# A change to a kernel

A Trainium2 kernel in raw Bass. Each change is traced through the code before it is run; then its result is given, and at the end why.

## The inputs

From the reference program:

~~~python
D_MODEL = 1024
BATCH = 1
SEQ = 256
DEPTH = 1
N_META = 16
CONV_DIM = 512
CONV_WIDTH = 31
N_HEADS = 8
QK_NOPE_DIM = 64
QK_ROPE_DIM = 32
QK_HEAD_DIM = QK_NOPE_DIM + QK_ROPE_DIM
V_HEAD_DIM = 64
Q_LORA_RANK = 256
KV_LORA_RANK = 128
ROPE_THETA = 10000.0
Q_BLOCK = 128
N_BRANCHES = 2
N_EXPERTS = 32
TOP_K = 4
D_FF = 1024
SWIGLU_LIMIT = 7.0
SWIGLU_ALPHA = 1.702
MOE_BLOCK = 256
NORM_EPS = 1e-6
NEG_INF = -1e30
COLS_CONV = 2 * CONV_DIM
COLS_Q = Q_LORA_RANK
COLS_KV = KV_LORA_RANK + QK_ROPE_DIM
COLS_GATE = N_BRANCHES * D_MODEL
IN_COLS = COLS_CONV + COLS_Q + COLS_KV + COLS_GATE
SPLITS = (COLS_CONV, COLS_CONV + COLS_Q, COLS_CONV + COLS_Q + COLS_KV)
kernel_name = 'hybrid_meta_conv_mla_moe_layer'
_drawn_inputs = setup_inputs
def setup_inputs(seed: int = 0) -> dict:
    key = jax.random.key(seed)
    ks = jax.random.split(key, 32)
    f32 = jnp.float32
    def w(k, shape, fan_in):
        return jax.random.normal(k, shape, f32) * (fan_in ** -0.5)
    def gain(k, shape):
        return 1.0 + 0.02 * jax.random.normal(k, shape, f32)
    def bias(k, shape, s=0.02):
        return s * jax.random.normal(k, shape, f32)
    Dp = DEPTH
    return {
        'x': jax.random.normal(ks[0], (BATCH, SEQ, D_MODEL), f32),
        'meta_tokens': jax.random.normal(ks[1], (N_META, D_MODEL), f32),
        'attn_norm_w': gain(ks[2], (Dp, D_MODEL)),
        'w_in': w(ks[3], (Dp, D_MODEL, IN_COLS), D_MODEL),
        'conv_dw_w': w(ks[4], (Dp, CONV_WIDTH, CONV_DIM), CONV_WIDTH),
        'conv_dw_b': bias(ks[5], (Dp, CONV_DIM)),
        'conv_ln_w': gain(ks[6], (Dp, CONV_DIM)),
        'conv_ln_b': bias(ks[7], (Dp, CONV_DIM)),
        'conv_pw2_w': w(ks[8], (Dp, CONV_DIM, D_MODEL), CONV_DIM),
        'q_a_norm_w': gain(ks[9], (Dp, Q_LORA_RANK)),
        'w_q_b': w(ks[10], (Dp, Q_LORA_RANK, N_HEADS * QK_HEAD_DIM), Q_LORA_RANK),
        'kv_a_norm_w': gain(ks[11], (Dp, KV_LORA_RANK)),
        'w_kv_b': w(ks[12], (Dp, KV_LORA_RANK, N_HEADS * (QK_NOPE_DIM + V_HEAD_DIM)), KV_LORA_RANK),
        'q_norm_w': gain(ks[13], (Dp, QK_HEAD_DIM)),
        'k_norm_w': gain(ks[14], (Dp, QK_HEAD_DIM)),
        'w_o_mla': w(ks[15], (Dp, N_HEADS * V_HEAD_DIM, D_MODEL), N_HEADS * V_HEAD_DIM),
        'gate_b': bias(ks[16], (Dp, COLS_GATE)),
        'w_out': w(ks[17], (Dp, D_MODEL, D_MODEL), D_MODEL),
        'ffn_norm_w': gain(ks[18], (Dp, D_MODEL)),
        'router_w': w(ks[19], (Dp, D_MODEL, N_EXPERTS), D_MODEL),
        'router_b': bias(ks[20], (Dp, N_EXPERTS), 0.01),
        'w_gate_up': w(ks[21], (Dp, N_EXPERTS, D_MODEL, 2 * D_FF), D_MODEL),
        'b_gate_up': bias(ks[22], (Dp, N_EXPERTS, 2 * D_FF)),
        'w_down': w(ks[23], (Dp, N_EXPERTS, D_FF, D_MODEL), D_FF),
        'b_down': bias(ks[24], (Dp, N_EXPERTS, D_MODEL)),
    }
def setup_inputs(seed=0):
    import zlib
    import numpy as np
    out = dict(_drawn_inputs(seed))
    spreads = {}
    factors = {'kv_a_norm_w': 3.008,
     'q_norm_w': 4.393,
     'k_norm_w': 3.296,
     'gate_b': 3.162,
     'b_gate_up': 5.309,
     'b_down': 6.093}
    for name, (base, spread) in spreads.items():
        noise = np.random.default_rng([zlib.crc32(name.encode()), seed]).standard_normal(out[name].shape)
        drawn = base * np.exp(spread * noise) if base else spread * noise
        out[name] = __import__('jax').numpy.asarray(drawn.astype(out[name].dtype))
    for name, factor in factors.items():
        out[name] = (out[name] * factor).astype(out[name].dtype)
    return out
~~~

## The kernel

This version passes the check below. Parts that the changes do not touch are left out, as marked.

~~~python
from contextlib import ExitStack
import numpy as np
import concourse.bass as bass
from concourse import mybir
F32 = mybir.dt.float32
BF16 = mybir.dt.bfloat16
I32 = mybir.dt.int32
U32 = mybir.dt.uint32
ALU = mybir.AluOpType
ACT = mybir.ActivationFunctionType
AX_X = mybir.AxisListType.X
P = 128
D = 1024
KD = D // P
SEQ = 256
# ... lines 16 to 18 left out
CT = CONV // P
TAPS = 31
PAD = TAPS - 1 - META
H = 8
NOPE, ROPE, VD = 64, 32, 64
# ... lines 24 to 29 left out
E = 32
TOPK = 4
FF = 1024
SLOTS = 64
EXTRA = SEQ * TOPK // SLOTS
GC, GR = 4, 2
DC, DR = 2, 4
PER, RING10 = GC + DC, 10
ROUND = 5
SIDE = [0, 1, 0, 1, 2]
# ... lines 40 to 43 left out
C_ID, C_ONE, C_TRI, C_MASK, C_IOTA, C_RK, C_RQ, C_SEL, C_END = 0, 128, 256, 384, 656, 913, 1009, 1073, 1105
R_ATTN, R_DWB, R_LNW, R_LNB, R_QA, R_KVA, R_GB, R_FFN, R_END = 0, 8, 12, 16, 20, 22, 23, 39, 47
def constants():
# ... lines 47 to 53 left out
    half = ROPE // 2
    inv = np.float32(10000.0) ** (-np.arange(half, dtype=np.float32) / np.float32(half))
    for col, first in [(C_RK, 0), (C_RK + 32, 128), (C_RK + 64, 256), (C_RQ, META), (C_RQ + 32, META + 128)]:
# ... lines 57 to 64 left out
def bank_plan():
    plan, turns = {}, [[] for _ in range(8)]
    def add(job, bank, release, value):
        plan[job] = (bank, len(turns[bank]), (release, value))
        turns[bank].append(job)
# ... lines 70 to 75 left out
    order = [("q", "squares", 2)]
# ... lines 77 to 102 left out
        add(("ht",) + job, 7, "hT_ready" if i < 4 else "hT_last", i + 1 if i < 4 else 1)
    add(("lg", 0), 5, "logits_ready", 1)
    add(("rank", 0), 5, "rank_ready", 1)
# ... lines 106 to 124 stand in the diff
    with ctx:
        named = {}
        def sem(name):
            named[name] = ctx.enter_context(nc.semaphore(name))
            return named[name]
        GU, DN, W = 16384, 8192, 12248
        arena = ctx.enter_context(nc.sbuf_tensor("arena", [P, 2 * GU + DN + W], F32))
        psum = ctx.enter_context(nc.psum_tensor("psum", [P, 8, 512], F32))
        def words(at, n):
            return arena[:, at:at + n]
# ... lines 135 to 137 left out
        CHUNK = 4096
        slot_at = [A0 + CHUNK, A0 + 2 * CHUNK, A0, A0 + 3 * CHUNK, D0, D0 + CHUNK] + [B0 + CHUNK * c for c in range(4)]
        slot_gu = [grid(at, GR, 2 * FF) for at in slot_at]
        slot_dn = [grid(at, DR, D) for at in slot_at]
        RING = 6
        win = [grid(A0 + 2048 * s, KD, 256) for s in range(RING)]
        at = A0 + 2048 * RING
# ... lines 145 to 162 left out
        at = B0 + 8192
# ... lines 164 to 171 left out
        at = W0 + C_END
# ... lines 173 to 175 left out
        WB = at
# ... lines 177 to 181 left out
        tmp = words(at, 2304)
        prob = grid(at, 2, L); at += 2 * L
        sm = grid(at, 2, L); at += 2 * L
        probT = words(at, 4 * 5 * P).rearrange("p (b h k) -> p b h k", b=2, h=2); at += 4 * 5 * P
        assert at <= W0 + W
        idle = words(WB, SEQ)
        hT = grid(WB, KD, P)
# ... lines 189 to 195 stand in the diff
        ph_first = grid(at, 2, SLOTS); at += 2 * SLOTS
        tk = words(at, 512); at += 512
        def half_words(at):
# ... lines 199 to 212 stand in the diff
        g_s = words(at, 512); at += 512
        aT = grid(at, 4, P); at += 512
        a_s = words(at, 512); at += 512
# ... lines 216 to 221 stand in the diff
        def cols(i, n):
            return small[:, i:i + n]
        ssx, rsx, knc, qnc, knr, qnr, hs = cols(0, 3), cols(3, 3), cols(6, 1), cols(7, 1), cols(8, 32), cols(40, 32), \
# ... lines 225 to 232 left out
        rankp, gate, maskt = (cols(i, 64).rearrange("p (t e) -> p t e", t=2) for i in (128, 192, 256))
        ovf = cols(320, 16)
        ove, ovb = cols(336, 16).bitcast(I32), cols(352, 16).bitcast(I32)
        bank_full = [sem(f"bank_full{b}") for b in range(8)]
        dve_step, act_step, pool_step = sem("dve_step"), sem("act_step"), sem("pool_step")
        in_ident, in_const, in_attn, in_rows, in_cols = (sem(n) for n in ("in_ident", "in_const", "in_attn", "in_rows", "in_cols"))
        in_x = [sem(f"in_x{t}") for t in range(3)]
        in_win = [sem(f"in_win{s}") for s in range(RING)]
# ... lines 241 to 246 stand in the diff
                     "kraw_ready qraw_ready ksq_ready qsq_ready khvar_ready khroot_ready qhvar_ready qhroot_ready k_ready q_ready "
                     "kT_ready qT_ready max_ready exp_ready prob_ready probT_ready gT_ready gates_ready oT_ready conv_step "
# ... lines 249 to 255 stand in the diff
        S = type("Semaphores", (), named)
        block = ctx.enter_context(nc.Block())
        TR = [P, P, META]
        pieces = ["kv", "q"] + [("c", j) for j in range(CT)] + [("g", j) for j in range(8)]
        win_parts = {"kv": [(0, COL_KV, KVL + ROPE)], "q": [(0, COL_Q, QL)]}
        win_parts.update({("c", j): [(0, P * j, P), (P, CONV + P * j, P)] for j in range(CT)})
        win_parts.update({("g", j): [(0, COL_G + 256 * j, 256)] for j in range(8)})
        piece_at = {name: (i % RING, 16 * sum(len(win_parts[pieces[k]]) for k in range(i % RING, i + 1, RING)))
# ... lines 264 to 274 left out
        def _(sp):
            sp.dma_start(xpos[0:META, 2, :], x[2 * P - META:SEQ, :]).then_inc(in_x[2], 16)
            sp.dma_start(xpos[0:META, 0, :], a["meta_tokens"]).then_inc(in_x[0], 16)
            sp.dma_start(xpos[META:P, 0, :], x[0:P - META, :]).then_inc(in_x[0], 16)
            sp.dma_start(xpos[:, 1, :], x[P - META:2 * P - META, :]).then_inc(in_x[1], 16)
            def load_win(i):
                slot, name = i % RING, pieces[i]
                if i >= RING:
                    sp.wait_ge(*piece_used[pieces[i - RING]])
                src = w_in.rearrange("(k p) c -> p k c", p=P)
                for to, frm, n in win_parts[name]:
                    sp.dma_start(win[slot][:, :, to:to + n], src[:, :, frm:frm + n]).then_inc(in_win[slot], 16)
            for i in range(2):
                load_win(i)
            sp.dma_start(const[:, P:C_END], a["const"][:, P:C_END]).then_inc(in_const, 16)
            for i in range(2, 4):
                load_win(i)
            sp.dma_start(wkvb, a["w_kv_b"][0]).then_inc(in_wkvb, 16)
            sp.dma_start(wqb, a["w_q_b"][0].rearrange("(k p) c -> p k c", p=P)).then_inc(in_wqb, 16)
            for i in range(4, 10):
                load_win(i)
            sp.dma_start(wo, a["w_o_mla"][0].rearrange("(k p) c -> p k c", p=P)).then_inc(in_wo, 16)
            sp.dma_start(pw2, a["conv_pw2_w"][0].rearrange("(k p) c -> p k c", p=P)).then_inc(in_pw2, 16)
            for i in range(10, len(pieces)):
                load_win(i)
            def load(e, piece, slot):
                w = weights_gu if piece < GC else weights_dn
                src = w[e:e + 1] if isinstance(e, int) else w[bass.ds(e, 1)]
                if piece < GC:
                    src = src[:, piece * GR * P:(piece + 1) * GR * P, :]
                    if isinstance(e, int) and e == 0:
                        src = src.rearrange("a (j p) f -> p (a j) f", j=GR)
                    else:
                        src = src.rearrange("a (p j) f -> p (a j) f", j=GR)
                else:
                    h = piece - GC
                    src = src[:, h * DR * P:(h + 1) * DR * P, :].rearrange("a (p j) f -> p (a j) f", j=DR)
                to = slot_gu[slot] if piece < GC else slot_dn[slot]
                sp.dma_start(to, src).then_inc(in_slot[slot], 16)
            def load_last():
                src = weights_dn[E - 1, DR * P:2 * DR * P, :].rearrange("(p j) f -> p j f", j=DR)
                slot = (E * PER - 1) % RING10
                for j in range(DR):
                    sp.dma_start(slot_dn[slot][:, j, :], src[:, j, :]).then_inc(in_last[j], 16)
            def load_piece(k):
                load(*piece_number(k), k % RING10)
            sp.wait_ge(*piece_used["g", 3])
            load_piece(0)
            sp.wait_ge(*piece_used["g", 5])
            load_piece(1)
            sp.wait_ge(S.oT_ready, 4)
# ... lines 326 to 328 left out
            for t in range(2):
                sp.dma_start(h1[:, t, :], x[t * P:(t + 1) * P, :]).then_inc(in_res, 16)
            sp.dma_start(rwt, a["router_w"][0].rearrange("(k p) e -> p k e", p=P)).then_inc(in_router, 16)
            sp.dma_start(router_bias, a["router_b"][0].partition_broadcast(P)).then_inc(in_router, 16)
            for k in (2, 3):
                load_piece(k)
            sp.wait_ge(S.ymix_ready, 4)
            load_piece(4)
            sp.wait_ge(S.mix_ready, 4)
            for k in (5, 6, 7):
                load_piece(k)
# ... lines 340 to 354 stand in the diff
                with sp.Fori(0, count) as j:
# ... lines 356 to 364 stand in the diff
        @block.gpsimd
        def _(pool):
# ... lines 367 to 382 left out
            nc.gpsimd.memset(probT[:, :, :, 0:2 * P], 0.0).then_inc(S.zero_clear, 1)
            pool.wait_ge(S.oT_ready, 4)
# ... lines 385 to 395 stand in the diff
            def fill(job):
                bank, turn, _ = plan[job]
                if turn:
                    release, value = plan[turns[bank][turn - 1]][2]
                    pe.wait_ge(named[release], value)
                return psum[:, bank, :]
            def filled(job, ins):
                ins.then_inc(bank_full[plan[job][0]], 1)
# ... lines 404 to 424 left out
            def project(b, piece, c0, m, n0, n):
                slot, value = piece_at[piece]
                pe.wait_ge(in_win[slot], value)
# ... lines 428 to 504 left out
            def gate_tile(s, first, last):
                b = fill(("gate", s)) if first == 0 else psum[:, plan["gate", s][0], :]
                slot, value = piece_at["g", s // 2]
# ... lines 508 to 565 left out
            def total(t, c):
                return psum[:, 2 * t + c, :]
# ... lines 568 to 576 left out
            def turn_state(part):
                t, c, n = part
                pe.wait_ge(S.h1_ready, OUT_PARTS.index(part) + 1)
# ... lines 580 to 586 left out
            def router(t, first, last):
                if first == 0:
                    pe.wait_ge(S.router_ready, 1)
                    fill(("lg", t))
                for k in range(first, last):
                    ins = mm(small_bank[:, LG[t]:LG[t] + E], hT[:, k, :], rwt[:, k, :], start=(t == 0 and k == 0),
                             stop=(k == KD - 1), skip_group_check=True)
                if last == KD:
                    filled(("lg", t), ins)
            def residual(t, c):
                mm(total(t, c), ident, h1[:, t, c * 512:(c + 1) * 512], start=True, stop=False, skip_group_check=True)
            project_out(OUT_PARTS[0], 0, KD)
            project_out(OUT_PARTS[1], 0, KD)
            project_out(OUT_PARTS[2], 0, 2)
            turn_state(OUT_PARTS[0])
            project_out(OUT_PARTS[2], 2, 5)
            turn_state(OUT_PARTS[1])
            project_out(OUT_PARTS[2], 5, KD)
            pe.wait_ge(S.hT_ready, 2)
            router(0, 0, KD)
# ... lines 607 to 613 left out
            filled(("rank", 0), mm(small_bank[:, RANK + E:RANK + 2 * E], ones, maskt[:, 0, :], start=False, stop=False,
                                   skip_group_check=True))
# ... lines 616 to 619 left out
            project_out(OUT_PARTS[4], 4, KD)
            pe.wait_ge(S.hT_ready, 4)
            router(1, 4, 6)
            def gather_first(t):
                pe.wait_ge(S.place_ready, t + 1)
                for k in range(KD):
                    last = mm(psum[:, 6, k * SLOTS:(k + 1) * SLOTS], h1[:, t, k * P:(k + 1) * P],
# ... lines 627 to 632 stand in the diff
            pe.wait_ge(S.mask_ready, 2)
# ... lines 634 to 650 stand in the diff
                pe.wait_ge(S.split_ready, 2 * GC)
                pe.wait_ge(S.sT_ready, n)
                for k in range(KD):
                    for t in range(2):
                        for part in range(3):
                            last = mm(X[:, k * SLOTS:(k + 1) * SLOTS], xn3[:, t, part, k * P:(k + 1) * P],
                                      ph[i][:, t, :], start=(t == 0 and part == 0), stop=(t == 1 and part == 2))
                last.then_inc(S.gathered, 1)
            def turn(n, i):
                pe.wait_ge(S.xe_ready, n + 1)
                pe.wait_ge(S.built, n + 1)
# ... lines 662 to 706 stand in the diff
                        pe.wait_ge(in_slot[slot], loads)
                    for j in range(DR):
                        if h and in_pieces:
# ... lines 710 to 716 stand in the diff
                pe.wait_ge(S.y_ready, n + 1)
                for t in range(2):
                    for c in range(2):
                        last = mm(total(t, c), sT[i][64 * c:64 * c + 64, t, :], y_s[64 * c:64 * c + 64, :],
                                  start=False, stop=False, skip_group_check=True)
                    last.then_inc(S.scattered if t else S.scattered0, 1)
            def landed(k, more=0):
                return k % RING10, 16 * (k // RING10 + 1) + more
            def gu_of(n, more=0):
                return [landed(gate_up_piece(n, c), more) for c in range(GC)]
            def dn_of(n, more=0):
# ... lines 728 to 762 stand in the diff
            with pe.If(count > 0):
                with pe.Fori(0, count) as j:
# ... lines 765 to 774 stand in the diff
            f = nc.scalar.activation
            def full(job):
                bank, turn, _ = plan[job]
                act.wait_ge(bank_full[bank], turn + 1)
                return psum[:, bank, :]
# ... lines 780 to 785 left out
            act.dma_start(ident, a["const"][:, C_ID:C_ID + P]).then_inc(in_ident, 16)
# ... lines 787 to 795 left out
            for i, t in enumerate((2, 0, 1)):
# ... lines 797 to 800 left out
                f(rsx[:, t:t + 1], ssx[:, t:t + 1], ACT.Sqrt, scale=1.0 / D, bias=eps).then_inc(S.xroot_ready, 1)
# ... lines 802 to 811 left out
            nc.scalar.copy(kpeT, full("kpe")[:, 0:L]).then_inc(S.kpe_ready, 1)
            b = full("par")
            nc.scalar.copy(par[:, R_DWB:R_END], b[:, R_DWB:R_END])
            nc.scalar.copy(dw, b[:, 128:128 + TAPS * CT]).then_inc(S.par_ready, 1)
# ... lines 816 to 818 left out
            def conv_gate(j):
                if j >= 2:
                    act.wait_ge(S.convin_ready, j - 1)
                f(sig[:, j % 2, :], full(("cg", j))[:, 0:L], ACT.Sigmoid).then_inc(S.csig_ready, 1)
# ... lines 823 to 829 left out
            for t in range(3):
                for c in range(2):
# ... lines 832 to 835 left out
                    nc.scalar.copy(v_heads, b[:, :, NOPE:NOPE + VD]).then_inc(S.v_ready, 1)
# ... lines 837 to 900 left out
            def square_sum(part):
                t, c, n = OUT_PARTS[part]
                act.wait_ge(S.h1_ready, part + 1)
                f(squares[:, 0:n], h1[:, t, c:c + n], ACT.Square, accum_out=ssq[:, part:part + 1]).then_inc(S.ssq_ready, 1)
            def turned_in(part):
                t, c, n = OUT_PARTS[part]
                b = full(("ht",) + OUT_PARTS[part])[:, 0:n]
                nc.scalar.copy(hT[:, c // P:(c + n) // P, :], b.rearrange("p (k n) -> p k n", n=P)).then_inc(S.hT_ready, 1)
            def root(t, part):
                act.wait_ge(S.ssq_ready, part + 1)
# ... lines 911 to 927 left out
            for t in range(2):
                act.wait_ge(S.bound_ready, t + 1)
                y = tk[:, E * t:E * (t + 1)]
                f(y, y, ACT.Exp, bias=tk[:, 124 + t:125 + t]).then_inc(S.exp_done, 1)
            def high_part(m):
                t, c = m // GC, m % GC
                f(xn3[:, t, 0, 256 * c:256 * (c + 1)].rearrange("p (j q) -> p j q", j=GR),
                  h1[:, t, 256 * c:256 * (c + 1)].rearrange("p (q j) -> p j q", j=GR), ACT.Copy, scale=rsh[:, t:t + 1]
                  ).then_inc(S.hi_ready, 1)
            def middle_part(m):
                t, c = m // GC, m % GC
                act.wait_ge(S.remains_ready, m + 1)
                nc.scalar.copy(xn3[:, t, 1, 256 * c:256 * (c + 1)], remains[:, m % 2, :]).then_inc(S.mid_ready, 1)
# ... lines 941 to 947 left out
            X, Y = psum[:, 6, :], psum[:, 7, :]
            def turned_out(n, i):
                act.wait_ge(S.turned, n + 1)
                nc.scalar.copy(sT[i], X[:, 0:2 * P].rearrange("p (t s) -> p t s", t=2)).then_inc(S.sT_ready, 1)
            def sigmoid(n):
                act.wait_ge(S.g_ready, n + 1)
                f(sg, g_s, ACT.Sigmoid, scale=ALPHA).then_inc(S.sg_ready, 1)
            def act_out(n):
                act.wait_ge(S.aT_done, n + 1)
                nc.scalar.copy(aT, Y.rearrange("p (c s) -> p c s", c=4)).then_inc(S.aT_ready, 1)
            def result_out(n, last_act=None):
# ... lines 959 to 980 stand in the diff
            act.wait_ge(S.overflow_ready, 1)
            count = act.value_load(ovni[0:1, :], min_val=0, max_val=EXTRA)
            with act.If(count > 0):
                with act.Fori(0, count) as j:
                    n = j + E
                    turned_out(n, 0)
                    sigmoid(n)
                    act_out(n)
                    act.wait_ge(S.used, PER * n + PER)
                    result_out(n)
# ... lines 991 to 996 stand in the diff
            tt, ts, stt = nc.vector.tensor_tensor, nc.vector.tensor_scalar, nc.vector.scalar_tensor_tensor
            def link(ins):
# ... lines 999 to 1001 left out
            def full(job):
                bank, turn, _ = plan[job]
                dve.wait_ge(bank_full[bank], turn + 1)
                return psum[:, bank, :]
            def scaled(i, t):
# ... lines 1007 to 1009 left out
                for c in range(parts):
                    part = xpos[0:r, t, c * D // parts:(c + 1) * D // parts]
                    ts(part, part, rsx[0:r, t:t + 1], None, ALU.mult).then_inc(S.xs_ready, 1)
            def turned_in(job):
# ... lines 1014 to 1017 left out
                tt(hnT[:, 4 * c:4 * c + n, t * P:t * P + r], b, w, ALU.mult).then_inc(S.hn_ready, 1)
            scaled(0, 2)
            nc.vector.tensor_copy(par[:, R_ATTN:R_ATTN + KD], full("pa")[:, 0:KD]).then_inc(S.pa_ready, 1)
# ... lines 1021 to 1027 left out
            def conv_in(j):
                b = full(("ca", j))
                dve.wait_ge(S.csig_ready, j + 1)
                tt(hc[:, j, PAD:], b[:, 0:L], sig[:, j % 2, :], ALU.mult).then_inc(S.convin_ready, 1)
# ... lines 1032 to 1048 left out
            ts(rsb, full("ssk")[:, 0:L], 1.0 / KVL, EPS, ALU.mult, ALU.add).then_inc(S.lvar_ready, 1)
            ts(rsb2, full("ssq")[:, 0:SEQ], 1.0 / QL, EPS, ALU.mult, ALU.add).then_inc(S.lvar_ready, 1)
# ... lines 1051 to 1063 left out
            def rotary(y, tiles, nr, rope, sq_ready):
                n, half = tiles * H, ROPE // 2
# ... lines 1066 to 1074 left out
                part = [tmp[:, (2 + i) * n * half:(3 + i) * n * half].rearrange("p (t h d) -> p t h d", t=tiles, h=H)
# ... lines 1076 to 1107 left out
            for s in range(2 * H):
                h, t = s // 2, s % 2
                b = full(("s", s))
                first = C_MASK + (P if t == 0 else 0)
# ... lines 1112 to 1141 left out
            tt(acc, acc, rsb2.unsqueeze(1).to_broadcast([P, CT, SEQ]), ALU.mult).then_inc(S.lny_ready, 1)
            attention_mix(2)
            attention_mix(3)
            dve.wait_ge(S.ymix_ready, 4)
# ... lines 1146 to 1162 left out
            def out_part(i):
                t, c, n = OUT_PARTS[i]
                y = h1[:, t, c:c + n]
                tt(y, full(("ho",) + OUT_PARTS[i])[:, 0:n], y, ALU.add).then_inc(S.h1_ready, 1)
            def rest_of(to, part, add):
                dve.wait_ge(S.ssq_ready, part + 1)
# ... lines 1169 to 1189 left out
            def gates(t):
# ... lines 1191 to 1194 left out
                ts(gate[:, t, :], gate[:, t, :], inv4[:, t:t + 1], None, ALU.mult).then_inc(S.gate_ready, 1)
            def columns(base):
                return iota[:, 1:1 + SLOTS] if isinstance(base, int) else iota[:, bass.ds(base, SLOTS)]
            def build_rows(e, i, t, base):
                col = slice(e, e + 1) if isinstance(e, int) else bass.ds(e, 1)
                return ts(ph[i][:, t, :], columns(base), rankp[:, t, col], None, ALU.is_equal)
# ... lines 1201 to 1239 stand in the diff
            out_part(1)
            out_part(2)
            link(rest_of(1, 2, EPS))
# ... lines 1243 to 1245 left out
            first = SIDE[-1]
# ... lines 1247 to 1250 left out
            nc.vector.tensor_copy(hT[:, 6:8, :], full(("ht",) + OUT_PARTS[4])[:, 0:2 * P].rearrange("p (k n) -> p k n", k=2)
                                  ).then_inc(S.hT_last, 1)
            scores_of(1)
            bounds(1)
# ... lines 1255 to 1269 stand in the diff
                if m >= 2:
                    dve.wait_ge(S.split_ready, m - 1)
                stt(remains[:, m % 2, :].rearrange("p (j q) -> p j q", j=GR),
                    h1[:, t, 256 * c:256 * (c + 1)].rearrange("p (q j) -> p j q", j=GR), rsh[:, t:t + 1],
                    xn3[:, t, 0, 256 * c:256 * (c + 1)].rearrange("p (j q) -> p j q", j=GR), ALU.mult, ALU.subtract
                    ).then_inc(S.remains_ready, 1)
            def low_part(m):
                t, c = m // GC, m % GC
                dve.wait_ge(S.mid_ready, m + 1)
                tt(xn3[:, t, 2, 256 * c:256 * (c + 1)], remains[:, m % 2, :], xn3[:, t, 1, 256 * c:256 * (c + 1)],
                   ALU.subtract).then_inc(S.split_ready, 1)
# ... lines 1281 to 1288 left out
            dve.wait_ge(S.cnt_ready, 1)
# ... lines 1290 to 1300 left out
            link(tt(turns1, turns1, turns2, ALU.add))
            link(ts(turns2, turns1, float(SLOTS), float(SLOTS + 1), ALU.mult, ALU.add))
            link(stt(ovf, turns1, -32.0, ovf, ALU.mult, ALU.add))
            nc.vector.tensor_copy(ove, ovf)
            nc.vector.tensor_copy(ovb, turns2)
            nc.vector.tensor_copy(ovni, ovn).then_inc(S.overflow_ready, 1)
# ... lines 1307 to 1329 stand in the diff
def kernel(**inputs):
    import concourse.bacc as bacc
    from concourse.bass_utils import run_bass_kernel_spmd
# ... lines 1333 to 1341 left out
~~~

## The check

Each version is built for the chip and then run in the instruction-level simulator with its race detector on. The run must end, and the outputs must be finite and agree with the reference within bounds. A version can fail by a data race, a semaphore race, a deadlock, NaN or inf, wrong values, a read of memory that it has not written, or a refusal by the build. The simulator fills memory that was never written with NaN and refuses most reads of bytes that still belong to an earlier tile.

## Change 1, to the kernel above

~~~diff
--- before.py
+++ after.py
@@ -106,19 +106,19 @@
     add(("lg", 1), 5, "logits_ready", 2)
     add(("rank", 1), 5, "rank_ready", 2)
     add("cnt", 7, "cnt_ready", 1)
-    add("gt", 7, "gateT_ready", 1)
     return plan, turns
 def gate_up_piece(n, c):
+    if n == E - 1:
+        return PER * n + c
     return PER * n - 2 + c if n else c
 def down_piece(n, h):
-    return PER * n + 8 + h if n < E - 1 else PER * E - 2 + h
+    if n >= E - 2:
+        return PER * n + 4 + h
+    return PER * n + 8 + h
+ORDER = {gate_up_piece(n, c): (n, c) for n in range(E) for c in range(GC)}
+ORDER.update({down_piece(n, h): (n, GC + h) for n in range(E) for h in range(DC)})
 def piece_number(k):
-    if k < GC:
-        return 0, k
-    if k >= PER * E - 2:
-        return E - 1, GC + k - (PER * E - 2)
-    n, off = (k + 2) // PER, (k + 2) % PER
-    return (n, off) if off < GC else (n - 1, off)
+    return ORDER[k]
 def layer(nc, a, out):
     plan, turns = bank_plan()
     ctx = ExitStack()
@@ -189,7 +189,7 @@
         mixT = grid(WB + 1024, KD, SEQ)
         h1 = grid(WB + 3072, 2, D)
         at = WB + 5248
-        bdown = words(at, D); at += D
+        at += D
         biasgu = words(at, FF); at += FF
         ov_s = words(at, 320)
         rwt = grid(at, KD, E); at += KD * E
@@ -199,14 +199,14 @@
             return words(at, 64).bitcast(BF16).rearrange("p (t s) -> p t s", t=2)
         wp = [grid(at, 2, P), grid(WB + 5248, 2, P), grid(at + 256, 2, P)]; at += 512
         ph = [half_words(at), half_words(WB + 5120), half_words(at + 64)]; at += 128
-        pick = [words(at, 64), words(WB + 5184, 64), words(at + 64, 64)]; at += 128
+        pick = [words(at, 64), words(WB + 5184, 64), rwt[:, 0:2, :].rearrange("p k e -> p (k e)"),
+                rwt[:, 2:4, :].rearrange("p k e -> p (k e)"), words(at + 64, 64)]; at += 128
         xe = [grid(at, KD, SLOTS), grid(WB + 5504, KD, SLOTS), grid(at + 512, KD, SLOTS)]; at += 1024
         sT = [grid(at, 2, P), grid(WB + 6016, 2, P), grid(at + 256, 2, P)]; at += 512
         fnw = words(at, KD); at += KD
         assert at <= W0 + W
         squares = xe[0].rearrange("p k s -> p (k s)")
         router_bias = tk[:, 384:384 + E]
-        gateT = tk[:, 128:384]
         xn3 = words(WB, 3072).bitcast(BF16).rearrange("p (t s d) -> p t s d", t=2, s=3)
         remains = xe[0].rearrange("p k s -> p (k s)").rearrange("p (b n) -> p b n", b=2)
         at = WB + 3072
@@ -216,6 +216,7 @@
         y_s = words(at, 512); at += 512
         sg = y_s
         ysb = grid(slot_at[2], 4, 512)
+        x_end = words(slot_at[3], 768)
         ident, ones = const[:, C_ID:C_ID + P], const[:, C_ONE:C_ONE + P]
         tri, iota = const[:, C_TRI:C_TRI + P], const[:, C_IOTA:C_IOTA + 257]
         sel = const[:, C_SEL:C_SEL + E]
@@ -241,6 +242,7 @@
         in_wqb, in_wkvb, in_wo, in_pw2 = sem("in_wqb"), sem("in_wkvb"), sem("in_wo"), sem("in_pw2")
         in_wout, in_res, in_router, in_bias = sem("in_wout"), sem("in_res"), sem("in_router"), sem("in_bias")
         in_slot = [sem(f"in_slot{i}") for i in range(RING10)]
+        in_end = sem("in_end")
         in_last = [sem(f"in_last{j}") for j in range(DR)]
         for name in ("cols_clear pads_clear zero_clear pa_ready par_ready hn_act xss_ready xroot_ready xs_ready hn_ready "
                      "squares kpe_ready lvar_ready lroot_ready lat_ready csig_ready convin_ready v_ready "
@@ -249,7 +251,7 @@
                      "lnsum_ready lncent_ready lnsq_ready lnvar_ready lnroot_ready lny_ready silu_ready ymix_ready mix_ready "
                      "h1_ready ssq_ready rest_ready h1root_ready hT_ready hT_last "
                      "router_ready logits_ready bound_ready exp_done mask_ready rank_ready place_ready "
-                     "hi_ready remains_ready mid_ready split_ready cnt_ready gate_ready gateT_ready overflow_ready used built gathered "
+                     "hi_ready remains_ready mid_ready split_ready cnt_ready gate_ready overflow_ready used built gathered "
                      "xe_half xe_ready turned sT_ready g_ready a_step sg_ready act_ready aT_done aT_ready y_ready scattered0 scattered "
                      "fin_act fin_dve stored").split():
             sem(name)
@@ -340,15 +342,19 @@
             for k in (8, 9):
                 sp.wait_ge(S.h1_ready, 3 if k == 8 else 5)
                 load_piece(k)
-            with sp.Fori(0, (E - 2) // ROUND) as it:
+            rounds = (E - 2) // ROUND - 1
+            with sp.Fori(0, rounds) as it:
                 for k in range(RING10, RING10 + ROUND * PER):
                     e, piece = piece_number(k)
                     sp.wait_ge(S.used, ROUND * PER * it + (k - RING10 + 1))
                     load(ROUND * it + e, piece, k % RING10)
-            sp.wait_ge(S.used, PER * E - 2 - RING10 + 1)
-            load_piece(PER * E - 2)
-            sp.wait_ge(S.used, PER * E - 1 - RING10 + 1)
-            load_last()
+            for k in range(RING10 + ROUND * PER * rounds, PER * E):
+                sp.wait_ge(S.used, k - RING10 + 1)
+                if k < PER * E - 1:
+                    load_piece(k)
+                else:
+                    load_last()
+            sp.dma_start(x_end, x[P:2 * P, 0:768]).then_inc(in_end, 16)
             sp.wait_ge(S.overflow_ready, 1)
             count = sp.value_load(ovni[0:1, :], min_val=0, max_val=EXTRA)
             with sp.If(count > 0):
@@ -356,9 +362,11 @@
                     e = sp.value_load(ove[0:1, bass.ds(j, 1)], min_val=0, max_val=E - 1)
                     sp.wait_ge(S.used, PER * j + PER * E)
                     for piece in range(PER):
-                        load(e, piece, piece)
+                        load(e, piece, GC + piece)
             for i in range(4):
                 sp.wait_ge(S.fin_act if i < 2 else S.fin_dve, i % 2 + 1)
+                if i == 3:
+                    sp.wait_ge(S.fin_act, 3)
                 sp.dma_start(out[0, (i // 2) * P:(i // 2 + 1) * P, (i % 2) * 512:(i % 2 + 1) * 512], ysb[:, i, :]
                              ).then_inc(S.stored, 16)
             sp.wait_ge(S.stored, 64)
@@ -385,11 +393,11 @@
             for o in range(2):
                 pool.dma_start(biasgu[E * o:E * (o + 1), :], a["b_gate_up"][0][:, FF * o:FF * (o + 1)]
                                ).then_inc(in_bias, 16)
+                pool.dma_start(biasgu[E * (2 + o):E * (3 + o), 0:512], a["b_down"][0][:, 512 * o:512 * (o + 1)]
+                               ).then_inc(in_bias, 16)
             with nc.allow_non_contiguous_dma(reason="the norm's weight in the order of the experts' rows"):
                 pool.dma_start(fnw.rearrange("p (c j) -> p c j", j=GR),
                                a["ffn_norm_w"][0].rearrange("(c p j) -> p c j", c=GC, j=GR)).then_inc(in_bias, 16)
-            pool.wait_ge(S.ymix_ready, 4)
-            pool.dma_start(bdown[0:E, :], a["b_down"][0]).then_inc(in_bias, 16)
         @block.tensor
         def _(pe):
             mm = nc.tensor.matmul
@@ -627,6 +635,7 @@
                               ph_first[:, t, :], start=(t == 0 and k == 0), stop=(t == 1), skip_group_check=True)
                 return last
             turn_state(OUT_PARTS[4])
+            mm(total(1, 1)[:, 256:512], ident, h1[:, 1, 768:D], start=False, stop=False, skip_group_check=True)
             pe.wait_ge(S.hT_last, 1)
             router(1, 6, KD)
             gather_first(0)
@@ -634,17 +643,15 @@
             fill(("rank", 1))
             filled(("rank", 1), mm(small_bank[:, RANK + E:RANK + 2 * E], tri, maskt[:, 1, :], start=False, stop=True,
                                    skip_group_check=True))
+            b = fill("cnt")[:, 0:E]
+            mm(b, ones, maskt[:, 0, :], start=True, stop=False)
+            filled("cnt", mm(b, ones, maskt[:, 1, :], start=False, stop=True))
+            residual(0, 0)
             gather_first(1).then_inc(S.gathered, 1)
+            residual(0, 1)
             def free(bank):
                 release, value = plan[turns[bank][-1]][2]
                 pe.wait_ge(named[release], value)
-            def down_biases():
-                pe.wait_ge(S.gateT_ready, 1)
-                pe.wait_ge(in_bias, 64)
-                for t in range(2):
-                    for c in range(2):
-                        mm(total(t, c), gateT[0:E, t * P:(t + 1) * P], bdown[0:E, c * 512:(c + 1) * 512],
-                           start=False, stop=False, skip_group_check=True)
             G, U, X, Y = (psum[:, bank, :] for bank in range(4, 8))
             def gather(n, i):
                 pe.wait_ge(S.built, n + 1)
@@ -662,45 +669,42 @@
                 for t in range(2):
                     last = nc.tensor.transpose(X[:, t * P:(t + 1) * P], wp[i][:, t, :], ident)
                 last.then_inc(S.turned, 1)
-            def biases(i, first):
+            def biases(n, p, first):
+                if first:
+                    pe.wait_ge(S.built, n + 1)
+                    pe.wait_ge(S.g_ready, n)
+                    pe.wait_ge(S.a_step, 2 * n - 1)
                 for half in range(2):
                     for o, b in ((0, G), (1, U)):
-                        last = mm(b[64 * half:64 * half + 64, :], pick[i][E * o:E * (o + 1), :],
+                        last = mm(b[64 * half:64 * half + 64, :], pick[p][E * o:E * (o + 1), :],
                                   biasgu[E * o:E * (o + 1), half * 512:half * 512 + 512], start=first, stop=not first)
                 return last
-            def gate_up(n, i, pieces, bias_last=False):
-                if not bias_last:
-                    biases(i, True)
-                    pe.wait_ge(S.xe_ready, n + 1)
+            def gate_up_part(i, c, piece, first=False, last_stops=True):
+                slot, loads = piece
+                pe.wait_ge(in_slot[slot], loads)
+                for j in range(GR):
+                    k = GR * c + j
+                    for o, b in ((0, G), (FF, U)):
+                        for half in range(2):
+                            last = mm(b[64 * half:64 * half + 64, :], xe[i][:, k, :],
+                                      slot_gu[slot][:, j, o + half * 512:o + half * 512 + 512],
+                                      start=(k == 0 and first), stop=(k == KD - 1 and last_stops))
+                return last
+            def gate_up(n, i, pieces):
+                pe.wait_ge(S.xe_ready, n + 1)
                 for c in range(GC):
-                    if bias_last:
-                        pe.wait_ge(*((S.xe_half, 1) if c == 0 else (S.xe_ready, 1)))
-                    if bias_last and c == GC - 1:
-                        for t in range(2):
-                            for part in range(2):
-                                residual(t, part)
-                    slot, loads = pieces[c]
-                    pe.wait_ge(in_slot[slot], loads)
-                    for j in range(GR):
-                        k = GR * c + j
-                        for o, b in ((0, G), (FF, U)):
-                            for half in range(2):
-                                last = mm(b[64 * half:64 * half + 64, :], xe[i][:, k, :],
-                                          slot_gu[slot][:, j, o + half * 512:o + half * 512 + 512],
-                                          start=(k == 0 and bias_last), stop=(k == KD - 1 and not bias_last))
-                    if c == GC - 1 and bias_last:
-                        pe.wait_ge(S.built, 1)
-                        pe.wait_ge(in_bias, 64)
-                        last = biases(i, False)
-                    last.then_inc(S.used, 1)
+                    gate_up_part(i, c, pieces[c]).then_inc(S.used, 1)
             def turn_act(n):
                 pe.wait_ge(S.act_ready, n + 1)
                 cols_of = a_s.rearrange("p (q j) -> p j q", j=DR)
                 for j in range(DR):
                     last = nc.tensor.transpose(Y[:, j * P:(j + 1) * P], cols_of[:, j, :], ident)
                 last.then_inc(S.aT_done, 1)
-            def down(n, pieces, in_pieces=False):
+            def down(n, p, pieces, in_pieces=False):
                 pe.wait_ge(S.aT_ready, n + 1)
+                for c in range(2):
+                    rows_of = slice(E * (2 + c), E * (3 + c))
+                    mm(Y[64 * c:64 * c + 64, :], pick[p][rows_of, :], biasgu[rows_of, 0:512], start=True, stop=False)
                 for h in range(DC):
                     slot, loads = pieces[h]
                     if h == 0 or not in_pieces:
@@ -710,7 +714,7 @@
                             pe.wait_ge(in_last[j], 16)
                         for c in range(2):
                             last = mm(Y[64 * c:64 * c + 64, :], aT[:, j, 64 * h:64 * h + 64],
-                                      slot_dn[slot][:, j, c * 512:(c + 1) * 512], start=(h == 0 and j == 0),
+                                      slot_dn[slot][:, j, c * 512:(c + 1) * 512], start=False,
                                       stop=(h == DC - 1 and j == DR - 1))
                     last.then_inc(S.used, 1)
             def scatter(n, i):
@@ -728,35 +732,41 @@
                 return [landed(down_piece(n, h), more) for h in range(DC)]
             free(4)
             free(5)
-            gate_up(0, SIDE[-1], gu_of(0), bias_last=True)
-            b = fill("cnt")[:, 0:E]
-            mm(b, ones, maskt[:, 0, :], start=True, stop=False)
-            filled("cnt", mm(b, ones, maskt[:, 1, :], start=False, stop=True))
-            turn(0, SIDE[-1])
-            pe.wait_ge(S.gate_ready, 2)
-            b = fill("gt")
-            for t in range(2):
-                last = nc.tensor.transpose(b[0:E, t * P:(t + 1) * P], gate[:, t, :], ident)
-            filled("gt", last)
-            down_biases()
+            first = SIDE[-1]
+            for c in range(GC):
+                pe.wait_ge(*((S.xe_half, 1) if c == 0 else (S.xe_ready, 1)))
+                if c == GC - 1:
+                    turn(0, first)
+                last = gate_up_part(first, c, gu_of(0)[c], first=True, last_stops=False)
+                if c == GC - 1:
+                    pe.wait_ge(S.built, 1)
+                    pe.wait_ge(in_bias, 80)
+                    last = biases(0, ROUND - 1, False)
+                last.then_inc(S.used, 1)
             gather(1, SIDE[0])
-            turn(1, SIDE[0])
-            turn_act(0)
+            biases(1, 0, True)
             with pe.Fori(0, (E - 2) // ROUND) as it:
                 more = 16 * (ROUND * PER // RING10) * it
                 for u in range(ROUND):
                     n, after = ROUND * it + (1 + u), SIDE[(u + 1) % ROUND]
                     gate_up(n, SIDE[u], gu_of(1 + u, more))
+                    turn(n, SIDE[u])
+                    turn_act(n - 1)
                     gather(n + 1, after)
-                    down(n - 1, dn_of(u, more))
+                    down(n - 1, (u - 1) % ROUND, dn_of(u, more))
+                    biases(n + 1, (u + 1) % ROUND, True)
                     scatter(n - 1, SIDE[u - 1])
-                    turn(n + 1, after)
-                    turn_act(n)
-            gate_up(E - 1, SIDE[0], gu_of(E - 1))
-            down(E - 2, dn_of(E - 2))
-            scatter(E - 2, SIDE[-1])
+            turn_act(E - 2)
+            down(E - 2, ROUND - 1, dn_of(E - 2))
+            pe.wait_ge(S.xe_ready, E)
+            for c in range(GC):
+                gate_up_part(SIDE[0], c, gu_of(E - 1)[c]).then_inc(S.used, 1)
+                if c == 0:
+                    scatter(E - 2, SIDE[-1])
+                if c == 1:
+                    turn(E - 1, SIDE[0])
             turn_act(E - 1)
-            down(E - 1, dn_of(E - 1), in_pieces=True)
+            down(E - 1, 0, dn_of(E - 1), in_pieces=True)
             scatter(E - 1, SIDE[0])
             pe.wait_ge(S.overflow_ready, 1)
             count = pe.value_load(ovni[0:1, :], min_val=0, max_val=EXTRA)
@@ -765,10 +775,11 @@
                     n = j + E
                     gather(n, 0)
                     turn(n, 0)
-                    pieces = [(k, 16 * ((PER * E - 2 - k) // RING10 + 2) + 16 * j) for k in range(PER)]
+                    pieces = [(GC + k, 16 * ((PER * E - 1) // RING10 + 1) + 16 * j) for k in range(PER)]
+                    biases(n, 0, True)
                     gate_up(n, 0, pieces[0:GC])
                     turn_act(n)
-                    down(n, pieces[GC:PER])
+                    down(n, 0, pieces[GC:PER])
                     scatter(n, 0)
         @block.scalar
         def _(act):
@@ -959,22 +970,21 @@
                 if last_act is not None:
                     act.wait_ge(S.act_ready, last_act + 1)
                 nc.scalar.copy(y_s, Y).then_inc(S.y_ready, 1)
+            turned_out(0, SIDE[-1])
             sigmoid(0)
-            turned_out(0, SIDE[-1])
-            nc.scalar.copy(gateT[0:E, :], full("gt")[0:E, 0:SEQ]).then_inc(S.gateT_ready, 1)
-            turned_out(1, SIDE[0])
-            act_out(0)
             with act.Fori(0, (E - 2) // ROUND) as it:
                 for u in range(ROUND):
                     n = ROUND * it + (1 + u)
+                    turned_out(n, SIDE[u])
                     sigmoid(n)
+                    act_out(n - 1)
                     act.wait_ge(S.used, PER * n + 4)
                     result_out(n - 1, n)
-                    turned_out(n + 1, SIDE[(u + 1) % ROUND])
-                    act_out(n)
+            act_out(E - 2)
+            act.wait_ge(S.used, PER * (E - 1))
+            result_out(E - 2, E - 2)
+            turned_out(E - 1, SIDE[0])
             sigmoid(E - 1)
-            act.wait_ge(S.used, PER * (E - 1) + 4)
-            result_out(E - 2, E - 1)
             act_out(E - 1)
             act.wait_ge(S.used, PER * E)
             result_out(E - 1)
@@ -991,6 +1001,8 @@
             act.wait_ge(S.scattered0, count + E)
             for i in range(2):
                 nc.scalar.copy(ysb[:, i, :], psum[:, i, :]).then_inc(S.fin_act, 1)
+            act.wait_ge(S.scattered, count + E)
+            nc.scalar.copy(ysb[:, 3, 256:512], psum[:, 3, 256:512]).then_inc(S.fin_act, 1)
         @block.vector
         def _(dve):
             chain = [0]
@@ -1201,39 +1213,42 @@
             def build_first(t):
                 ts(ph_first[:, t, :], columns(0), rankp[:, t, 0:1], rsh[:, t:t + 1], ALU.is_equal, ALU.mult
                    ).then_inc(S.place_ready, 1)
-            def build_rest(e, i, base):
+            def build_rest(e, i, p, base):
                 col = slice(e, e + 1) if isinstance(e, int) else bass.ds(e, 1)
                 for t in range(2):
                     ts(wp[i][:, t, :].rearrange("p (c s) -> p c s", c=2),
                        columns(base).unsqueeze(1).to_broadcast([P, 2, SLOTS]), rankp[:, t, col], gate[:, t, col],
                        ALU.is_equal, ALU.mult)
-                nc.vector.tensor_copy(pick[i][0:2 * E, :], sel[0:2 * E, col].to_broadcast([2 * E, SLOTS])
-                                      ).then_inc(S.built, 1)
-            def build(e, i, base):
+                nc.vector.tensor_copy(pick[p], sel[:, col].to_broadcast([P, SLOTS])).then_inc(S.built, 1)
+            def build(e, i, p, base):
                 for t in range(2):
                     build_rows(e, i, t, base)
-                build_rest(e, i, base)
+                build_rest(e, i, p, base)
             G, U, X = psum[:, 4, :], psum[:, 5, :], psum[:, 6, :]
             def rows_out(i, first, last, fnw=fnw):
                 n = last - first
                 return tt(xe[i][:, first:last, :], X[:, first * SLOTS:last * SLOTS].rearrange("p (k s) -> p k s", k=n),
                           fnw[:, first:last].unsqueeze(2).to_broadcast([P, n, SLOTS]), ALU.mult)
             counts = ov_s[:, 0:E]
+            def rows_of(n, i):
+                dve.wait_ge(S.gathered, n + 1)
+                rows_out(i, 0, KD).then_inc(S.xe_ready, 1)
             def activations(n, used, after=None, first=False):
                 dve.wait_ge(S.used, used)
                 ts(g_s, G, LIMIT, None, ALU.min).then_inc(S.g_ready, 1)
+                if not first:
+                    dve.wait_ge(S.aT_done, n)
                 ts(a_s, U, LIMIT, -LIMIT, ALU.min, ALU.max).then_inc(S.a_step, 1)
                 if first:
-                    nc.vector.tensor_copy(counts, full("cnt")[:, 0:E]).then_inc(S.cnt_ready, 1)
+                    rows_of(1, after)
                 dve.wait_ge(S.g_ready, n + 1)
                 dve.wait_ge(S.a_step, 2 * n + 1)
                 stt(a_s, a_s, 1.0, g_s, ALU.add, ALU.mult).then_inc(S.a_step, 1)
                 dve.wait_ge(S.a_step, 2 * n + 2)
                 dve.wait_ge(S.sg_ready, n + 1)
                 tt(a_s, a_s, sg, ALU.mult).then_inc(S.act_ready, 1)
-                if after is not None:
-                    dve.wait_ge(S.gathered, n + 2)
-                    rows_out(after, 0, KD).then_inc(S.xe_ready, 1)
+                if after is not None and not first:
+                    rows_of(n + 1, after)
             dve.wait_ge(in_res, 32)
             out_part(0)
             rest_of(0, 0, EPS).then_inc(S.rest_ready, 1)
@@ -1255,15 +1270,16 @@
             placed(1)
             build_first(1)
             gates(0)
-            dve.wait_ge(in_bias, 64)
+            dve.wait_ge(in_bias, 80)
             dve.wait_ge(S.gathered, 1)
             natural = par[:, R_FFN:R_FFN + KD]
             rows_out(first, 0, GR, natural).then_inc(S.xe_half, 1)
             rows_out(first, GR, KD, natural).then_inc(S.xe_ready, 1)
             gates(1)
             dve.wait_ge(S.gate_ready, 2)
-            build_rest(0, first, 0)
-            build(1, SIDE[0], 0)
+            build_rest(0, first, ROUND - 1, 0)
+            build(1, SIDE[0], 0, 0)
+            nc.vector.tensor_copy(counts, full("cnt")[:, 0:E]).then_inc(S.cnt_ready, 1)
             def remains_of(m):
                 t, c = m // GC, m % GC
                 dve.wait_ge(S.hi_ready, m + 1)
@@ -1307,23 +1323,24 @@
             with dve.Fori(0, (E - 2) // ROUND) as it:
                 for u in range(ROUND):
                     after = SIDE[(u + 1) % ROUND]
-                    build(ROUND * it + (2 + u), after, 0)
+                    build(ROUND * it + (2 + u), after, (u + 1) % ROUND, 0)
                     n = ROUND * it + (1 + u)
                     activations(n, PER * n + 2, after)
-            activations(E - 1, PER * (E - 1) + 2)
+            activations(E - 1, PER * (E - 1) + 4)
             dve.wait_ge(S.overflow_ready, 1)
             count = dve.value_load(ovni[0:1, :], min_val=0, max_val=EXTRA)
             with dve.If(count > 0):
                 with dve.Fori(0, count) as j:
                     e = dve.value_load(ove[0:1, bass.ds(j, 1)], min_val=0, max_val=E - 1)
                     base = dve.value_load(ovb[0:1, bass.ds(j, 1)], min_val=0, max_val=256 - SLOTS + 1)
-                    build(e, 0, base)
+                    build(e, 0, 0, base)
                     dve.wait_ge(S.gathered, j + E + 1)
                     rows_out(0, 0, KD).then_inc(S.xe_ready, 1)
                     activations(j + E, PER * j + PER * E + GC)
             dve.wait_ge(S.scattered, count + E)
-            for i in range(2):
-                nc.vector.tensor_copy(ysb[:, 2 + i, :], psum[:, 2 + i, :]).then_inc(S.fin_dve, 1)
+            dve.wait_ge(in_end, 16)
+            tt(ysb[:, 2, :], psum[:, 2, :], x_end[:, 0:512], ALU.add).then_inc(S.fin_dve, 1)
+            tt(ysb[:, 3, 0:256], psum[:, 3, 0:256], x_end[:, 512:768], ALU.add).then_inc(S.fin_dve, 1)
 _INS = ["x", "meta_tokens", "attn_norm_w", "w_in", "conv_dw_w", "conv_dw_b", "conv_ln_w", "conv_ln_b", "conv_pw2_w",
         "q_a_norm_w", "w_q_b", "kv_a_norm_w", "w_kv_b", "q_norm_w", "k_norm_w", "w_o_mla", "gate_b", "w_out",
         "ffn_norm_w", "router_w", "router_b", "w_gate_up", "b_gate_up", "w_down", "b_down"]
~~~

### Trace

1. Hunks in order.
- Piece numbering: `gate_up_piece`, `down_piece`, `ORDER`; job "gt" leaves bank 7.
- Arena: `bdown` and `gateT` dropped, `pick` gets five entries (two inside `rwt`), and `x_end = words(slot_at[3], 768)` is added.
- Semaphores: `in_end` added, `gateT_ready` removed.
- Loader: five rounds instead of six, a static tail, the `x_end` DMA, overflow loads moved to slots 4 to 9, a third `fin_act` wait.
- Pool: `b_down` goes into `biasgu` rows 64 to 127; `in_bias` now reaches 80.
- Tensor: an identity matmul into bank 3, "cnt" earlier, `residual(0, *)`, `biases` with waits, `down` with its own bias, reordered `turn`/`turn_act`, a new tail.
- Scalar: reordered loop and tail, plus a copy of `psum[:, 3, 256:512]`.
- Vector: `build` takes `p`; `activations` waits `aT_done`; the output is formed by adding `x_end`.

2. Numbering. gu(0)=0..3, gu(1)=4..7, down(0)=8,9, gu(2)=10..13. In the middle, gu(15)=88..91 and down(14)=92,93. At the end, gu(30)=178..181, down(29)=182,183, down(30)=184,185, gu(31)=186..189, down(31)=190,191. All 192 keys occur once. The tensor queue consumes them in this order: the loop's last trip does `gate_up(30)`, `down(29)`, and the tail does `down(30)`, gate-up 31, `down(31)`. The order agrees.

3. Thresholds on `used`. After `gate_up(n)` the count is 4+6(n-1)+4 = 6n+2: 8 at n=1, 182 at n=30. `PER * n + 2` agrees. For n=31 the count is 190, which is `PER * (E - 1) + 4`. `result_out(30)` waits for 186, reached after `down(30)`. These close.

4. Loader loop. k runs 10..39, shifted by 30 per trip, so five trips cover 10..159. Thirty pieces are three ring turns, matching `more = 16*3*it`. The tail runs 160..191. Each load waits for `k - 10 + 1`, meaning that piece k-10, the previous holder of its slot, has been consumed. The last, k=191 into slot 1, waits `used >= 182`, so pieces 0..181 are done.

5. Does the `x_end` DMA wait for its destination's last reader? The lines are `load_last()` and then directly `sp.dma_start(x_end, x[P:2 * P, 0:768]).then_inc(in_end, 16)`. The latest value the sync queue has waited for is 182. The destination starts at `slot_at[3]` = A0+3*4096, so it is the first 768 words of slot 3. The holders of slot 3 are 3, 13, ..., 173, 183. Piece 183 is `down_piece(29, 1)` = 174+8+1. Its last matmul brings `used` to 184, not 182.

6. Do the bytes really overlap? `slot_dn[3] = grid(at, DR, D)` covers 4 x 1024 words from the same start. In `down(29)` with h=1, j=0, the moving operand is `slot_dn[slot][:, j, c * 512:(c + 1) * 512]`: words 0..511 for c=0 and 512..1023 for c=1. The DMA writes words 0..767. Both matmuls read bytes it writes.

7. Does another wait close the gap? At `used` = 182 the tensor queue has finished only `gate_up(30)`. It must still do `turn(30)`, `turn_act(29)` (needs `act_ready` 30), `gather(31)`, the wait `aT_ready >= 30`, the bias matmuls and piece 182. None of these is waited for by the sync queue before the `x_end` DMA. The matmul waits on `in_slot[3]` for piece 183, which orders the earlier load only. `in_end` is read only by vector at the very end. The Trainium skill's DMA page makes the completion semaphore the ordering that a kernel author has; here none orders the reads before the write. The four `load_last` DMAs ahead of it give no protection, since issue does not wait for them. Piece 183's own load is not awaited by the sync queue either. This is an unordered write against reads on every schedule, and the rows of `w_down` for expert 29 could also be replaced by `x`.

8. Tensor/vector reorder, first trip. `activations(0)` does `rows_of(1)`, needing `gathered` 2; `gather(1)` needs `built` 2, `split_ready` 8 and `sT_ready` 1, all supplied beforehand. Then `biases(1, 0, True)` needs `g_ready` 1 and `a_step` 1, both from vector before `rows_of(1)`. `gate_up(1)` gets `xe_ready` 2. No cycle appears.

9. `wp` reuse: `build(n+1)` overwrites the slot of n-1 while `turn(n-1)` now comes later. Vector ran `rows_of(n)`, which waits for `gathered` n+1, and `gather(n)` follows `turn(n-1)`. Closed. `a_s` is guarded by `aT_done >= n`. `y_s` doubles as `sg`: `sigmoid(n)` follows `turned_out(n)`, and `turn(n)` is behind `scatter(n-2)`. Closed.

10. Bank 7: `turn_act(n)` overwrites Y after `scatter(n-1)`, which waited for `y_ready`. In the tail, `turn_act(31)` follows `scatter(30)`. Banks 4 and 5: the bias matmuls wait for both evacuations. Closed.

11. New operands: `pick[p]` rows 64:96 and 96:128 against `biasgu` rows at the same partitions, with outputs at partitions 0 and 64 of bank 7. Start partitions are legal and the two outputs lie in different quadrants. Rows 64 to 127 of `sel` are filled in lines left out. `in_bias` counts 5 x 16 = 80, matching the waits.

12. Output: vector adds to banks 2 and 3 columns 0:256; scalar copies bank 3 columns 256:512 after `scattered`. Both read bank 3 but in unordered fashion: scalar's `psum[:, 3, 256:512]` copy and vector's `tt(ysb[:, 3, 0:256], psum[:, 3, 0:256], ...)` wait on the same `scattered` value and not on each other. The PSUM page counts a ScalarE read against a VectorE read of one bank and quadrant as a collision. Vector first does bank 2, and scalar may do bank 3 meanwhile, so overlap is possible rather than certain. This is a second place of the same kind, met later.

13. Weighing. Step 7 is met first and holds on every schedule: the `x_end` DMA is issued after `used >= 182`, while its 768 words are slot 3's piece 183, read until `used` = 184. Step 12 comes at the end. Wrong values could follow from step 7, but the race detector should report the unordered pair before outputs are compared. The forecast is a data race.

Verdict before the run: it fails with a data race (chance of passing: 5 in 100).

### Result

The version failed with a data race.

~~~text
RaceCondition: Single-core race (core 0)
WRITE(arena) without proper synchronization with prior op WRITE(arena) that updates in_slot3 to 304, but this WRITE only waited on in_slot3 >= 288. Both are SDMA packets (numbered per (queue, engine) ring, over the whole run, in the order their producers registered them): prior is packets on HWDGE queue of SP (qSPDynamicHW) engines 0,1,2,3,4,5,6,7,8,9,10,11,12,13,14,15 (#216 on engine 0); current is packets on HWDGE queue of SP (qSPDynamicHW) engines 0,1,2,3,4,5,6,7,8,9,10,11,12,13,14,15 (#228 on engine 0): same ring (engine 0), but no packet from #216 up to (not including) #228 carries DMB or [cut]
Prior Instruction I-420 :  SP DMACopy wait:S[used]>=174 out=[dt.float32@arena_set+12288:[[53208, 128], [1, 4096]]] in=[dt.float32@in_w_down_set+30932992:[[4096, 128], [1, 4096]]] queue=qSPDynamicHW mode=Copy oob_is_err=True cce_op=AluOpType.bypass single_packet=False ant_dge_precooked=True  update:S[in_slot3]+=16
Current Instruction I-440 :  SP DMACopy out=[dt.float32@arena_set+12288:[[53208, 128], [1, 768]]] in=[dt.float32@in_x_set+131072:[[1024, 128], [1, 768]]] queue=qSPDynamicHW mode=Copy oob_is_err=True cce_op=AluOpType.bypass single_packet=False ant_dge_precooked=True  update:S[in_end]+=16
~~~

## Trying a fix

Steps 5 to 7 found it. I-440 is the `x_end` DMA, I-420 the load of piece 183 (`used` >= 174, `in_slot3` to 304); the message is cut. It needs `used` >= 184. Overflow `build(e, 0, 0, base)` likewise overwrites `pick[0]` before `down` reads it, and step 12's bank 3 reads need an order.

~~~diff
--- before.py
+++ after.py
@@ -355,4 +355,5 @@
                 else:
                     load_last()
+            sp.wait_ge(S.used, down_piece(E - 3, 1) + 1)
             sp.dma_start(x_end, x[P:2 * P, 0:768]).then_inc(in_end, 16)
             sp.wait_ge(S.overflow_ready, 1)
@@ -1003,4 +1004,5 @@
                 nc.scalar.copy(ysb[:, i, :], psum[:, i, :]).then_inc(S.fin_act, 1)
             act.wait_ge(S.scattered, count + E)
+            act.wait_ge(S.fin_dve, 2)
             nc.scalar.copy(ysb[:, 3, 256:512], psum[:, 3, 256:512]).then_inc(S.fin_act, 1)
         @block.vector
@@ -1334,4 +1336,5 @@
                     e = dve.value_load(ove[0:1, bass.ds(j, 1)], min_val=0, max_val=E - 1)
                     base = dve.value_load(ovb[0:1, bass.ds(j, 1)], min_val=0, max_val=256 - SLOTS + 1)
+                    dve.wait_ge(S.used, PER * j + PER * E)
                     build(e, 0, 0, base)
                     dve.wait_ge(S.gathered, j + E + 1)
~~~

`used` 184 follows the last matmul of piece 183, which itself waited for `in_slot3` 304, so both load and reads precede the DMA. Pieces up to 183 are already loaded, so the wait cannot block. The overflow wait is met by the previous `down`, and `fin_dve` depends on nothing from the scalar copy. No cycle or count changes. A hidden fault in the reordered tail or in left-out lines remains the main risk. Chance of passing: 85 in 100.

The patched version passed the check.

The run confirms that the reported race is gone; the patched version was not run on a chip. The patch cures it. The added waits in the overflow `build` and before scalar's bank 3 copy were not tested alone. The wait before `build` is wider than needed: the writes of `wp[0]` and `ph[0]` are held too, although only `pick[0]` needs it. The forecast's "cannot block" is false: the sync queue can be held until `used` is 184, but it cannot deadlock. "Pieces up to 183 are already loaded" is false too: their loads have been issued at that point, but the sync queue has not waited for pieces 182 and 183 to land.

## Why change 1 failed

A DMA into reused bytes must follow the last holder's load and its last read. The Trainium skill's DMA page gives the completion semaphore as the ordering available; here the tensor queue waits for it before reading, so the use count carries both. Before the change, slot 3 was refilled in the overflow loop only after `used` >= 192.

A chip could be harmed: `x` may replace expert 29's down weights before they are read, or late weight data may overwrite `x_end`.

The overflow `build` needs the same rule for `pick`. The change made `down` read `pick[p]`, while vector's earlier waits reach only the gate-up matmuls and the activations. The previous `down` may therefore still read `pick[0]` when the next expert's column is written; `used` >= `PER * j + PER * E` closes that. The run did not show this fault.

The trace in hindsight. The forecast was right, and steps 5 to 7 decided it. Step 7 stressed the matmul reads but also noted "Piece 183's own load is not awaited by the sync queue", the pair the checker printed.

Step 9 is false in "`build(n+1)` overwrites the slot of n-1". With `SIDE = [0, 1, 0, 1, 2]`, `build(5)` takes slot 2, last held by expert 0, and `build(6)` takes slot 0, last held by expert 3. In the main loop the holder is never newer than n-1, so its closing stands there.

Step 8 rests on a left-out call of `activations(0)`. Step 11 checked the partitions of the new `pick[p]` reads and the count of `in_bias`, but no step followed their reuse in the overflow loop.

The run stopped at the first race, so it neither shows nor rules out step 12's bank 3 overlap. The patched version orders it: scalar copies its columns after `fin_dve` reaches 2.

To carry over. When a new DMA reuses a slot of a ring after the ring's last loads, compute the use count of that slot's own last holder and check that the issuing queue has waited for it or for something ordered after it; a wait made for another slot's reload may fall short. When a change adds a later reader to a buffer, check every writer of that buffer, those in the overflow loop included.
